# A change to a kernel

A Trainium2 kernel in Tile. Each change is traced through the code before it is run; then its result is given, and at the end why.

## The inputs

From the reference program:

~~~python
D_MODEL = 1024
BATCH = 1
SEQ = 256
DEPTH = 2
D_FF = 2816
NORM_EPS = 1e-5
CONV_W = 3
HEAD_SIZE = 64
N_HEADS = D_MODEL // HEAD_SIZE
D_DECAY_LORA = 64
D_AAA_LORA = 64
D_MV_LORA = 32
D_GATE_LORA = 160
GN_EPS = 64e-5
N_MIX = 6
N_CONV = (DEPTH + 1) // 2
N_RWKV = DEPTH // 2
N_VRES = max(N_RWKV - 1, 0)
kernel_name = "hybrid_shortconv_rwkv7_macaron"
_drawn_inputs = setup_inputs
def setup_inputs(seed: int = 0) -> dict:
    key = jax.random.key(seed)
    ks = iter(jax.random.split(key, 40))
    nrm = lambda shape, scale: jax.random.normal(next(ks), shape, jnp.float32) * scale
    uni = lambda shape, lo, hi: jax.random.uniform(next(ks), shape, jnp.float32, lo, hi)
    D, F, H, N = D_MODEL, D_FF, N_HEADS, HEAD_SIZE
    R = N_RWKV
    return {
        "x": nrm((BATCH, SEQ, D), 1.0),
        "norm_g": 1.0 + nrm((DEPTH, 3, D), 0.02),
        "final_g": 1.0 + nrm((D,), 0.02),
        "ffn_w_gu": nrm((DEPTH, 2, D, 2 * F), D ** -0.5),
        "ffn_w_d": nrm((DEPTH, 2, F, D), F ** -0.5),
        "conv_w_in": nrm((N_CONV, D, 3 * D), D ** -0.5),
        "conv_w": nrm((N_CONV, CONV_W, D), CONV_W ** -0.5),
        "conv_w_out": nrm((N_CONV, D, D), D ** -0.5),
        "rwkv_mu": uni((R, N_MIX, D), 0.0, 1.0),
        "rwkv_w_rkv": nrm((R, 3, D, D), D ** -0.5),
        "rwkv_w0": uni((R, D), -5.0, 1.0),
        "rwkv_w1": nrm((R, D, D_DECAY_LORA), D ** -0.5),
        "rwkv_w2": nrm((R, D_DECAY_LORA, D), 0.1 * D_DECAY_LORA ** -0.5),
        "rwkv_a0": nrm((R, D), 0.1),
        "rwkv_a1": nrm((R, D, D_AAA_LORA), D ** -0.5),
        "rwkv_a2": nrm((R, D_AAA_LORA, D), 0.1 * D_AAA_LORA ** -0.5),
        "rwkv_g1": nrm((R, D, D_GATE_LORA), D ** -0.5),
        "rwkv_g2": nrm((R, D_GATE_LORA, D), D_GATE_LORA ** -0.5),
        "rwkv_k_k": 0.85 + nrm((R, D), 0.02),
        "rwkv_k_a": 1.0 + nrm((R, D), 0.02),
        "rwkv_r_k": nrm((R, H, N), 0.1),
        "rwkv_ln_w": 1.0 + nrm((R, D), 0.02),
        "rwkv_ln_b": nrm((R, D), 0.02),
        "rwkv_w_o": nrm((R, D, D), D ** -0.5),
        "rwkv_v0": 1.0 + nrm((N_VRES, D), 0.1),
        "rwkv_v1": nrm((N_VRES, D, D_MV_LORA), D ** -0.5),
        "rwkv_v2": nrm((N_VRES, D_MV_LORA, D), 0.1 * D_MV_LORA ** -0.5),
    }
def setup_inputs(seed=0):
    import zlib
    import numpy as np
    out = dict(_drawn_inputs(seed))
    spreads = {}
    factors = {'final_g': 21.532,
     'rwkv_w1': 8.0,
     'rwkv_w2': 8.0,
     'rwkv_a0': 2.925,
     'rwkv_a1': 4.096,
     'rwkv_a2': 3.281,
     'rwkv_k_k': 200.0,
     'rwkv_k_a': 6.442,
     'rwkv_ln_w': 58.918,
     'rwkv_ln_b': 61.254}
    for name, (base, spread) in spreads.items():
        noise = np.random.default_rng([zlib.crc32(name.encode()), seed]).standard_normal(out[name].shape)
        drawn = base * np.exp(spread * noise) if base else spread * noise
        out[name] = __import__('jax').numpy.asarray(drawn.astype(out[name].dtype))
    for name, factor in factors.items():
        out[name] = (out[name] * factor).astype(out[name].dtype)
    return out
~~~

## The kernel

This version passes the check below. Parts that the changes do not touch are left out, as marked.

~~~python
from collections import deque
from contextlib import ExitStack, contextmanager, nullcontext
from types import SimpleNamespace
import concourse.bass as bass
import concourse.tile as tile
from concourse import mybir
from concourse._compat import with_exitstack
from concourse.masks import make_identity
F32 = mybir.dt.float32
F32R = mybir.dt.float32r
AF = mybir.ActivationFunctionType
ALU = mybir.AluOpType
AX = mybir.AxisListType
T = 256
D = 1024
F = 2816
H = 16
KT = D // 128
FT = F // 128
KAPPA = 0.6065306597126334
class Trunk:
    def __init__(self, ctx, tc, bufs):
        self.tc, self.nc = tc, tc.nc
        nc = tc.nc
        self.const = ctx.enter_context(tc.tile_pool(name="const", bufs=1))
        self.rwp = ctx.enter_context(tc.tile_pool(name="rwp", bufs=1))
        self.front = ctx.enter_context(tc.tile_pool(name="front", bufs=1))
        self.dram = ctx.enter_context(tc.tile_pool(name="dram", bufs=1, space=bass.MemoryType.DRAM))
        self.parts, self.to_part, self.to_split, self.to_store = {}, deque(), deque(), deque()
        self.trp = ctx.enter_context(tc.tile_pool(name="trp", bufs=2, space=bass.MemoryType.PSUM))
        self.turn = False
        self.raw_bufs, self.hi_bufs, self.lo_bufs = bufs
        self.fixed = self.const.tile([128, 1298], F32, name="fixed")
# ... lines 34 to 36 left out
        self.x = self.const.tile([128, 2, D], F32, name="x")
        self.nhalf = self.fixed_cols(8)
        nc.gpsimd.memset(self.nhalf, -0.5)
    def load(self, dst, src):
        return self.tc.keep_in_program_order(self.nc.sync.dma_start(dst, src))
    def mm(self, out, lhsT, rhs):
        self.tc.keep_in_program_order(self.nc.tensor.matmul(out, lhsT, rhs, start=True, stop=True))
    def tp(self, out, in_):
        self.tc.keep_in_program_order(self.nc.tensor.transpose(out=out, in_=in_, identity=self.ident))
    def fixed_cols(self, n):
        c0 = self.fixed_used
        self.fixed_used += n
        return self.fixed[:, c0:c0 + n]
    @contextmanager
    def wide_weights(self):
        with self.tc.tile_pool(name="wp", bufs=1, reuse_waits="tile") as self.wp:
            yield
    @contextmanager
    def banks(self, **bufs):
        with self.tc.tile_pool(name="ps", bufs=1, space=bass.MemoryType.PSUM, reuse_waits="tile") as ps:
            self.ps, self.bank_bufs = ps, bufs
            self.mm_tags = deque(bufs)
            yield
    def bank(self, tag, name=None):
        return self.ps.tile([128, 512], F32, tag=tag, name=name or tag, bufs=self.bank_bufs[tag])
    def mm_bank(self, name):
        self.mm_tags.rotate(-1)
        return self.bank(self.mm_tags[-1], name)
    def tr_bank(self, name):
        return self.trp.tile([128, 512], F32, tag="tr", name=name, bufs=2)
    def weights(self, src, shape, name, between=()):
        nc = self.nc
        raw = self.wp.tile(shape, F32, tag="raw", name="raw_" + name, bufs=self.raw_bufs)
        hi = self.wp.tile(shape, F32R, tag="whi", name="hi_" + name, bufs=self.hi_bufs)
        lo = self.wp.tile(shape, F32R, tag="wlo", name="lo_" + name, bufs=self.lo_bufs)
# ... lines 72 to 84 left out
    def product(self, out, xh, xl, wh, wl, start, stop, keep=lambda z: z):
        mm = self.nc.tensor.matmul
        keep(mm(out, xh, wh, start=start, stop=False))
        keep(mm(out, xh, wl, start=False, stop=False))
        keep(mm(out, xl, wh, start=False, stop=stop))
    def split(self, hi, lo, src, keep=lambda z: z):
        keep(self.nc.scalar.copy(hi, src))
        keep(self.nc.vector.tensor_tensor(lo, src, hi.bitcast(F32), ALU.subtract))
    def wide(self, shape, name, tag="xg", bufs=3):
        return self.front.tile(shape, F32, name=name, tag=tag, bufs=bufs)
    def bcast_row(self, row, name):
        g = self.wide([128, D], name, "g", 1)
        for h in range(2):
            hs = slice(h * 512, h * 512 + 512)
            self.load(g[:, hs], row[hs].partition_broadcast(128))
        return g
    def halves(self, t):
        nc, pool = self.nc, self.front
        junk = self.wide([128, D], "junk")
        ss = pool.tile([128, 3], F32, name="ss", tag="ss", bufs=2)
        used = []
        def half(h, c0=0, n=512):
            hs = slice(h * 512 + c0, h * 512 + c0 + n)
            i = len(used)
            used.append(nc.scalar.activation(junk[:, hs], self.x[:, t, hs], AF.Square, accum_out=ss[:, i:i + 1]))
        def rstd():
            ms = pool.tile([128, 2], F32, name="ms", tag="ms", bufs=2)
            if len(used) == 3:
                nc.vector.tensor_tensor(ss[:, 0:1], ss[:, 0:1], ss[:, 1:2], ALU.add)
            n = len(used) - 1
            nc.vector.tensor_scalar(ms[:, 0:1], ss[:, 0:1], 1.0 / D, 1e-5, op0=ALU.mult, op1=ALU.add)
            nc.vector.scalar_tensor_tensor(ms[:, 1:2], ss[:, n:n + 1], 1.0 / D, ms[:, 0:1], ALU.mult, ALU.add)
            rs = pool.tile([128, 1], F32, name="rs", tag="rs", bufs=4)
            self.last_rs = nc.gpsimd.tensor_tensor(rs, ms[:, 1:2], self.nhalf[:, 0:1], ALU.pow)
            return rs
        return half, rstd
    def norm_T(self, g, first=None):
        nc = self.nc
        xh = self.front.tile([128, KT, T], F32R, name="xh")
        xl = self.front.tile([128, KT, T], F32R, name="xl")
# ... lines 125 to 166 left out
    def norm_rows(self):
# ... lines 168 to 171 left out
        after = SimpleNamespace(first=None, late=deque())
        after.ready = [self.narrow(("k", 0, i), "k") for i in range(3)]
        def turn(t):
            out = []
            for h in range(2):
                out.append(self.tr_bank("hT"))
                for j in range(4):
                    nc.tensor.transpose(out=out[h][:, j * 128:(j + 1) * 128],
                                        in_=xn[t][:, h * 512 + j * 128:h * 512 + (j + 1) * 128], identity=self.ident)
            return out
# ... lines 182 to 194 left out
        after.turn = turn
        return step, after
    def project_out(self, ah, al, kt, w_out, alpha, groups, step, out, beside=True, kc=2):
        nc = self.nc
        acc = [[self.mm_bank(f"acc{t}{h}") for h in range(2)] for t in range(2)]
# ... lines 200 to 236 left out
    def ffn_weights(self, w_gu, c=0, kh=0, between=()):
        between = between or (lambda: None,) * (c == 0 and kh == 1)
        wv = w_gu.rearrange("(k p) f -> p k f", p=128)
        return self.weights(tuple(wv[:, 4 * kh:4 * kh + 4, u * F + c * 256:u * F + c * 256 + 256] for u in range(2)),
                            [128, 4, 2, 256], "gu", between)
    def conv_weights(self, w_in, c=0, kh=0):
        between = (lambda: None,) * (c == 0 and kh == 1)
        wv = w_in.rearrange("(k p) f -> p k f", p=128)[:, 4 * kh:4 * kh + 4]
        if c < 4:
            return self.weights(tuple(wv[:, :, u * D + c * 256:u * D + c * 256 + 256] for u in (1, 2)),
                                [128, 4, 2, 256], "ci", between)
        return self.weights(wv[:, :, c * 512 - 4 * 512:c * 512 - 3 * 512], [128, 4, 512], "ci")
    def inner_part(self, normed, ps, ws, t, ks, keep):
        wh, wl = (z.rearrange("p k u f -> p k (u f)") if len(z.shape) == 4 else z for z in ws)
        ts = slice(t * 128, t * 128 + 128)
        for k in ks:
            self.product(ps, normed.xh[:, k, ts], normed.xl[:, k, ts], wh[:, k % 4], wl[:, k % 4],
                         k == 0, k == KT - 1, keep)
# ... lines 255 to 267 left out
    def ffn(self, normed, w_gu, w_d, follow, beside=True, first=0):
        nc, tc = self.nc, self.tc
        with tc.tile_pool(name="ffn", bufs=1, side="right", reuse_waits="tile") as pool, \
                (nullcontext() if normed.ps else self.banks(mm=6)):
            rstd = normed.rstd
            ah = pool.tile([128, FT, T], F32R, name="ah")
            al = pool.tile([128, FT, T], F32R, name="al")
            if normed.ps:
                normed.ready.extend(self.ffn_weights(w_gu, 1, kh) for kh in range(2))
            for c in range(FT // 2):
# ... lines 278 to 282 left out
                for t in range(2):
                    s = pool.tile([128, 256], F32, name="s", tag="s", bufs=2)
# ... lines 285 to 287 left out
                    a = pool.tile([128, 256], F32, name="a", tag="a", bufs=2)
# ... lines 289 to 296 left out
    def conv(self, normed, w_in, cw, w_out, follow):
        nc, tc = self.nc, self.tc
        with tc.tile_pool(name="conv", bufs=1, reuse_waits="tile") as pool, self.banks(mm=6):
            rstd = normed.rstd
            uh = pool.tile([128, KT, T], F32R, name="uh")
            ul = pool.tile([128, KT, T], F32R, name="ul")
            cT = pool.tile([128, KT, T], F32, name="cT")
            project = lambda c: self.inner(normed, "ci", lambda c, kh: self.conv_weights(w_in, c, kh), c)
            for c in range(4):
# ... lines 306 to 308 left out
                for t in range(2):
                    s = pool.tile([128, 256], F32, name="s", tag="s", bufs=2)
                    nc.scalar.activation(s, ps[t][:, 0:256], AF.Copy, scale=rstd[t])
                    z = pool.tile([128, 256], F32, name="z", tag="z", bufs=2)
# ... lines 313 to 316 left out
                for j in range(2):
                    k = 2 * c + j
                    nc.vector.tensor_scalar(cT[:, k], pt[:, j], cw[:, 2, k:k + 1], None, op0=ALU.mult)
                    nc.vector.scalar_tensor_tensor(cT[:, k, 1:], pt[:, j, :T - 1], cw[:, 1, k:k + 1], cT[:, k, 1:],
                                                   ALU.mult, ALU.add)
                    nc.vector.scalar_tensor_tensor(cT[:, k, 2:], pt[:, j, :T - 2], cw[:, 0, k:k + 1], cT[:, k, 2:],
                                                   ALU.mult, ALU.add)
            for c in range(2):
                self.part_some(1)
                ps = project(4 + c)
                b = pool.tile([128, 2, 512], F32, name="b", tag="b", bufs=2)
                for t in range(2):
                    nc.scalar.activation(b[:, t], ps[t], AF.Copy, scale=rstd[t])
                for i in range(2):
                    pt = self.tr_bank("bT").rearrange("p (j t) -> p j t", j=2)
                    for t in range(2):
                        for j in range(2):
                            jj = 2 * i + j
                            nc.tensor.transpose(out=pt[:, j, t * 128:t * 128 + 128],
                                                in_=b[:, t, jj * 128:jj * 128 + 128], identity=self.ident)
                    ks = slice(4 * c + 2 * i, 4 * c + 2 * i + 2)
                    u = pool.tile([128, 2, T], F32, name="u", tag="u", bufs=2)
                    nc.vector.tensor_tensor(u, pt, cT[:, ks], ALU.mult)
                    self.split(uh[:, ks], ul[:, ks], u)
            step, out = follow()
            self.project_out(uh, ul, KT, w_out, 1.0, [1, 1, 2], step, out)
        return out
    def channel_vectors(self, rows, src_list):
# ... lines 345 to 347 left out
        for src in src_list:
            s = src.rearrange("m (k p) -> (m k) p", p=128)
            self.load(v[r0:r0 + s.shape[0]], s)
            r0 += s.shape[0]
        pt = self.tr_bank("cvT")
        nc.tensor.transpose(out=pt[:, :rows], in_=v, identity=self.ident[:rows, :rows])
        vT = self.fixed_cols(rows)
        nc.vector.tensor_copy(vT, pt[:, :rows])
        return vT
    def wkv_constants(self):
        nc = self.nc
        sel = nc.gpsimd.affine_select
        def tri(op):
            m = self.fixed_cols(64)
            nc.gpsimd.memset(m, 1.0)
            for e in range(2):
                r = slice(64 * e, 64 * e + 64)
                sel(out=m[r], in_=m[r], pattern=[[1, 64]], base=0, channel_multiplier=-1, compare_op=op, fill=0.0)
            return m
        self.masks = self.fixed[:, self.fixed_used:self.fixed_used + 128]
        self.strict = tri(ALU.is_gt)
        self.incl = tri(ALU.is_ge)
        self.eye = self.fixed_cols(64)
        nc.gpsimd.tensor_tensor(self.eye, self.incl, self.strict, ALU.subtract)
        self.lev = {}
        for l in (1, 2, 4, 8, 16):
            self.lev[l] = m = self.fixed_cols(64 if l == 1 else 128)
            nc.gpsimd.memset(m, 0.0)
            for e in range(2):
                r = slice(64 * e, 64 * e + 64)
                me = m[r] if l == 1 else m[r, 64 * e:64 * e + 64]
                v = me.rearrange("p (b h r) -> p b h r", h=2, r=l)[:, :, 0]
                nc.gpsimd.memset(v, 1.0)
                nb = 32 // l
                sel(out=v, in_=v, pattern=[[-2 * l, nb], [0, l]], base=-l, channel_multiplier=1,
                    compare_op=ALU.is_ge, fill=0.0)
                sel(out=v, in_=v, pattern=[[2 * l, nb], [0, l]], base=2 * l - 1, channel_multiplier=-1,
                    compare_op=ALU.is_ge, fill=0.0)
                sel(out=me, in_=me, pattern=[[-1, 64]], base=0, channel_multiplier=1,
                    compare_op=ALU.not_equal, fill=1.0)
        self.lev1T = self.fixed_cols(64)
        nc.vector.transpose(self.lev1T, self.lev[1])
        self.cum = self.fixed_cols(128)
        nc.gpsimd.memset(self.cum, 0.0)
        for e in range(2):
            r = slice(64 * e, 64 * e + 64)
            nc.gpsimd.tensor_copy(self.cum[r, r], self.incl[r])
        pt = self.tr_bank("count")
        ones = self.fixed_cols(8)
        nc.gpsimd.memset(ones, 1.0)
        nc.tensor.matmul(pt[:, 0:8], self.cum, ones, start=True, stop=True)
        self.decay = self.fixed_cols(8)
        for i, (m, a) in enumerate(((-KAPPA / 2, 0.0), (KAPPA / 2, 0.0), (-KAPPA / 2, KAPPA / 2))):
            nc.vector.tensor_scalar(self.decay[:, i:i + 1], pt[:, i:i + 1], m, a, op0=ALU.mult, op1=ALU.add)
    def wkv_static(self, pool):
        nc = self.nc
        self.xfix, self.p32 = [], []
        for i in range(2):
            xfix = pool.tile([128, 4, 64], F32, name=f"xfix{i}")
            p32 = pool.tile([128, 4, 64], F32, name=f"p32{i}")
            for z in (xfix, p32):
                nc.gpsimd.tensor_copy(z, self.eye.unsqueeze(1).broadcast_to([128, 4, 64]))
            self.xfix.append(xfix)
            self.p32.append(p32)
    @staticmethod
    def tokens(z, c, e):
        return z[64 * c:64 * c + 64].rearrange("p (q e j) -> p q e j", e=2, j=64)[:, :, e]
    def wkv_inverse(self, pool, u, par):
        nc = self.nc
        x0, p32 = self.xfix[par], self.p32[par]
        all4 = lambda m: m.unsqueeze(1).broadcast_to([128, 4, 64])
        src = None
        def ready(l):
            old = x0 if l == 1 else src[:, :, 1]
            xr = pool.tile([128, 4, 2, 64], F32, name=f"xr{par}", bufs=1) if l > 1 else None
            def rest():
                if l > 2:
                    n = 2 if l < 32 else 1
                    nc.scalar.copy(xr[:, :, 0:n], src[:, :, 0:n])
                elif l == 2:
                    nc.gpsimd.tensor_tensor(xr[:, :, 0], x0, all4(self.lev1T), ALU.mult)
                    nc.scalar.copy(xr[:, :, 1], src[:, :, 1])
            if l < 32:
                pb = pool.tile([128, 4, 64], F32, name=f"pb{par}", bufs=1)
                nc.vector.transpose(pb, old)
                rest()
                if l == 1:
                    nc.vector.tensor_tensor(pb, pb, all4(self.lev[l]), ALU.mult)
                else:
                    pd = pool.tile([128, 4, 2, 64], F32, name=f"pd{par}", bufs=1)
                    nc.vector.tensor_tensor(pd, pb.unsqueeze(2).broadcast_to([128, 4, 2, 64]),
                                            self.lev[l].rearrange("p (e m) -> p e m", e=2).unsqueeze(1).broadcast_to([128, 4, 2, 64]), ALU.mult)
                    pb = pd
            else:
                pb = p32
                for e in range(2):
                    lo, hi = slice(64 * e, 64 * e + 32), slice(64 * e + 32, 64 * e + 64)
                    nc.vector.transpose(pb[hi, :, 0:32], old[lo, :, 32:64])
                rest()
            return pb, xr
        pb, xr = ready(1)
        yield
        for l in (1, 2, 4, 8, 16, 32):
            i0, i1 = 0 if l > 1 else 1, 2 if l < 32 else 1
            src = self.bank("xr").rearrange("p (q i m) -> p q i m", q=4, i=2)
            for q in range(4):
                if 1 < l < 32:
                    self.mm(src[:, q], pb[:, q].rearrange("p e m -> p (e m)"), xr[:, q])
                    continue
                for e in range(2):
                    re = slice(64 * e, 64 * e + 64)
                    rhs = x0[re, q].unsqueeze(1) if l == 1 else xr[re, q, 0:i1]
                    self.mm(src[re, q, i0:i1], pb[re, q], rhs)
            yield
            if l < 32:
                pb, xr = ready(2 * l)
            else:
                u["tt"] = pool.tile([128, 2, 2, 64], F32, name="tt", bufs=2)
                nc.scalar.copy(u["tt"].rearrange("p c q m -> p (c q) m"), src[:, :, 0])
            yield
    def wkv_chunk(self, pool, u, c, first, nxt, y):
        nc = self.nc
        ar, bkt, br, tt, hvu, pc = u["ar"], u["bkt"], u["br"], u["tt"], u["hvu"][c], u["pc"][:, :, c]
        if first:
            for e in range(2):
                nc.gpsimd.memset(hvu[64 * e:64 * e + 64, :, e], 0.0)
        ps = self.bank("ch").rearrange("p (i q m) -> p i q m", i=4, q=2)
        both = [(p, e, slice(64 * e, 64 * e + 64), slice(64 - 64 * e, 128 - 64 * e)) for p in range(2) for e in range(2)]
        halves = both[0:2]
        for p, e, re, ro in both:
            self.mm(ps[re, 0, p], ar[:, c, p, e, 0], hvu[:, p, e])
        for p, e, re, ro in both:
            self.mm(ps[ro, 2, p], ar[:, c, p, e, 1], hvu[:, p, e])
        yield
        rc = pool.tile([128, 2, 64], F32, name="rc", bufs=1)
        nc.scalar.copy(rc, ps[:, 0])
        if nxt is not None and not first:
            hp = pool.tile([128, 2, 64], F32, name="hp", bufs=1)
            for _, e, re, ro in halves:
                nc.gpsimd.tensor_tensor(hp[re], hvu[re, :, e], pc[re].unsqueeze(2).broadcast_to([64, 2, 64]), ALU.mult)
        yield
        for p, e, re, ro in both:
            self.mm(ps[re, 1, p], tt[re, c, p], rc[re, p])
        yield
        for _, e, re, ro in halves:
            (nc.vector.tensor_copy, nc.scalar.copy)[e](hvu[re, :, e], ps[re, 1])
        for _, e, re, ro in halves:
            nc.scalar.copy(self.tokens(y, c, e), ps[ro, 2])
        yield
        if nxt is not None:
            for p, e, re, ro in both:
                self.mm(ps[re, 3, p], bkt[:, c, p, e], hvu[:, p, e])
        for p, e, re, ro in both:
            self.mm(ps[ro, 0, p], br[re, c, p], hvu[re, p, e])
        yield
        if nxt is not None:
            for _, e, re, ro in halves if first else ():
                nc.vector.tensor_tensor(nxt[re, :, e], ps[re, 3], pc[re].unsqueeze(2).broadcast_to([64, 2, 64]), ALU.mult)
            for p, e, re, ro in both:
                if not first:
                    nc.vector.scalar_tensor_tensor(nxt[re, p, e], ps[re, 3, p], pc[re, p:p + 1], hp[re, p], ALU.mult,
                                                   ALU.add)
        for _, e, re, ro in halves:
            yv = self.tokens(y, c, e)
            nc.vector.tensor_tensor(yv, ps[ro, 0], yv, ALU.add)
        yield
    def part_later(self, key, src):
        self.to_part.append((key, src))
    def part_some(self, n):
        nc = self.nc
        while self.to_store:
            key, hl = self.to_store.popleft()
            self.parts[key] = self.dram.tile([128, 2, 512], F32, name="parts_%d" % len(self.parts))
# ... lines 521 to 527 left out
        for _ in range(min(n, len(self.to_part))):
# ... lines 529 to 533 left out
    def part_tile(self, name):
        return self.rwp.tile([128, 2, 512], F32, tag="hl", name=name, bufs=8)
    def narrow(self, key, name):
        hl = self.part_tile("hl_" + name)
        self.load(hl, self.parts[key])
        return hl[:, 0].bitcast(F32R), hl[:, 1].bitcast(F32R)
# ... lines 540 to 557 left out
    def rwkv(self, normed, g, mu, wa1, prm, follow, w_gu, ctx):
        nc, tc = self.nc, self.tc
        with tc.tile_pool(name="rwkv", bufs=1, side="right", reuse_waits="tile") as cp:
            xs = {n: [cp.tile([128, KT, T], F32R, name=f"x{n}{p}") for p in "hl"] for n in "rv"}
            xs["k"] = [self.front.tile([128, KT, T], F32R, name="x" + p) for p in "hl"]
            gT = cp.tile([128, 2, T], F32, name="gT")
            g2 = self.wide([128, D], "g2a", "g", 1), cp.tile([128, 256], F32, name="g2b")
            rows = {}
            def row_tile(q, *names):
                tl = self.wide([128, len(names), 256], "rows")
                for i, n in enumerate(names):
                    self.load(tl[:, i], prm[n][q * 256:q * 256 + 256].partition_broadcast(128))
                    rows[q, n] = tl[:, i]
            def row_loads():
                row_tile(0, "k_k", "k_a", "r_k")
                row_tile(0, "ln_w", "ln_b")
                self.load(g2[0], prm["g2"][0:128])
                for j in range(4):
                    self.load(g2[1][32 * j:32 * j + 32], prm["g2"][128:160, 256 * j:256 * j + 256])
            lora = []
            for n in "wa":
                lT = cp.tile([65, T], F32, name=n + "T")
                o = cp.tile([65, D], F32, name=n + "2")
                lora.append((lT, o))
            krv = {}
            def project(q, n, bank, keep=lambda z: z):
                xh, xl = xs[n]
                at = {}
                def run(k0, ws):
# ... lines 587 to 596 left out
                    if k0 == KT - 2:
                        krv[q, n] = cp.tile([128, 2, 256], F32, name="p" + n, bufs=3 if n == "v" else 2)
# ... lines 599 to 602 left out
            with tc.tile_pool(name="rwkvA", bufs=1, reuse_waits="tile") as pool, self.banks(mm=6):
                P = [p for q in (1, 2, 3) for n in "krv" for p in project(q, n, "pj", self.tc.keep_in_program_order)]
                loaded = {}
                def ahead():
                    for i in range(4):
                        loaded[i] = [self.narrow(P[i][0][0], "n")]
# ... lines 609 to 612 left out
            def first_weights():
                for kh in range(2):
                    parts = [cp.tile([128, 4, 2, 256], F32, name=f"w{kh}{p}", tag=f"x{'rv'[kh]}{p}") for p in "hl"]
                    first.append([z.bitcast(F32R) for z in parts])
                    for k in (0, 2):
                        for u in range(2):
                            yield ("gu", 4 * kh + k, u), [z[:, k:k + 2, u] for z in parts]
            ctx.enter_context(self.banks(G=1, xr=1, ch=1, fin=1, pj=2))
            with tc.tile_pool(name="rwkvB", bufs=1, reuse_waits="tile") as pool:
# ... lines 622 to 624 left out
    def rwkv_inputs(self, pool, normed, g, mu, wa1, prm, xs, lora, gT, project, row_loads, ahead):
        nc = self.nc
        hT = pool.tile([128, KT, T + 1], F32, name="hT")
        nc.gpsimd.memset(hT[:, :, 0:1], 0.0)
        for lT, _ in lora:
# ... lines 630 to 633 left out
        xx = pool.tile([128, KT, T], F32, name="xx")
        def here(t, banks):
            for h, pt in enumerate(banks):
                for j in range(4):
                    k, out = 4 * h + j, slice(1 + t * 128, 129 + t * 128)
                    if h + t < 2:
                        nc.scalar.activation(hT[:, k, out], pt[:, j * 128:j * 128 + 128], AF.Copy, scale=g[:, k:k + 1])
                    else:
                        nc.vector.tensor_scalar(hT[:, k, out], pt[:, j * 128:j * 128 + 128], g[:, k:k + 1], None,
                                                op0=ALU.mult)
        def less(t):
            ts = slice(t * 128, t * 128 + 128)
            nc.vector.tensor_tensor(xx[:, :, ts], hT[:, :, ts], h0[:, :, ts], ALU.subtract)
        def adapt(t, ks):
            for k in ks:
                for i, w in enumerate(wa1[k // 4]):
                    t0 = t * 128 + 1 - i
                    keep(nc.tensor.matmul(wa[:, t * 128:t * 128 + 128], w[:, k % 4], hT[:, k, t0:t0 + 128],
                                          start=i + k == 0, stop=i == 1 and k == KT - 1))
        def mix(i, k0, n):
            m = pool.tile([128, n, T], F32, name="xs", bufs=3)
            for k in range(k0, k0 + n):
                nc.vector.scalar_tensor_tensor(m[:, k - k0], xx[:, k], mu[:, i, k:k + 1], h0[:, k],
                                               ALU.mult, ALU.add)
            return m
        wg = pool.tile([128, KT, 256], F32, name="l5")
        pg = [self.mm_bank("l") for _ in range(2)]
        def gate_weights():
            self.load(wg[:, :, 0:160], prm["g1"].rearrange("(k p) n -> p k n", p=128))
            for j in range(1, 4):
                nc.gpsimd.tensor_copy(wg[:, :, 128 + 32 * j:160 + 32 * j], wg[:, :, 128:160])
        def gate():
            for k0 in range(0, KT, 2):
                m = mix(5, k0, 2)
                for j in range(2):
                    for i, z in enumerate(pg):
                        keep(nc.tensor.matmul(z[:, 0:T], wg[:, k0 + j, i * 128:i * 128 + 128], m[:, j], start=k0 + j == 0,
                                              stop=k0 + j == KT - 1))
        steps = [(k0, n, *p) for n in "krv" for k0, p in zip(range(0, KT, 2), project(0, n, "mm", keep))]
        parts, ws, runs = {}, deque(), deque()
        row_loads()
        for i, n in enumerate("wa"):
            self.load(lora[i][1][0:64], prm[n + "2"])
            self.load(lora[i][1][64:65], prm[n + "0"])
        def weights(m):
            if m < len(steps):
                ws.append([self.narrow(z, steps[m][1]) for z in steps[m][2]])
        with self.tc.manual_schedule(engines={mybir.EngineType.Activation, mybir.EngineType.DVE}):
            here(0, normed.banks)
            ws.extend([z] for z in normed.ready)
# ... lines 684 to 691 left out
            for m in range(len(steps) + 2):
                if m < len(steps):
                    k0, n = steps[m][0:2]
                    hi, lo = (z[:, k0:k0 + 2] for z in xs[n])
                    parts[m] = hi, lo, mix(dict(k=1, r=0, v=2)[n], k0, 2)
                    nc.scalar.copy(parts[m][0], parts[m][2])
                    weights(m + 3)
                if m == 2:
                    nc.scalar.activation(lora[0][0][0:64], wa[0:64, 0:T], AF.Tanh)
                    nc.scalar.copy(lora[1][0][0:64], wa[64:128, 0:T])
                if m == 9:
                    gate_weights()
                if 0 <= m - 2:
                    deque(runs.popleft())
                if 0 <= m - 1 < len(steps):
                    hi, lo, z = parts.pop(m - 1)
                    nc.vector.tensor_tensor(lo, z, hi.bitcast(F32), ALU.subtract)
                    runs.append(steps[m - 1][3](ws.popleft()))
                    next(runs[-1])
            gate()
            ahead()
            for i, z in enumerate(pg):
                nc.scalar.activation(gT[:, i], z[:, 0:T], AF.Tanh, scale=0.5)
                nc.vector.tensor_scalar(gT[:, i], gT[:, i], 0.5, 0.5, op0=ALU.mult, op1=ALU.add)
    def rwkv_heads(self, pool, prm, krv, lora, gT, g2, rows, row_tile, P, loaded, follow,
                   first_weights, first):
        nc = self.nc
        tt, stt = nc.vector.tensor_tensor, nc.vector.scalar_tensor_tensor
        hd = lambda z: z.rearrange("p (h j) -> p h j", j=64)
        bc = lambda z: z.unsqueeze(2).broadcast_to([128, 4, 64])
        T2 = lambda name, b=1: pool.tile([128, 256], F32, name=name, bufs=b)
        s4 = lambda name, b=2: pool.tile([128, 4], F32, name=name, bufs=b)
        us, o = [], {}
        keep = self.tc.keep_in_program_order
        def front(n):
            q, t = divmod(n, 2)
            ts, cs = slice(t * 128, t * 128 + 128), slice(q * 256, q * 256 + 256)
            u = dict(bon=s4("bon", 4), hvu=[])
            us.append(u)
            k, r = (krv[q, i][:, t] for i in "kr")
            P, iP, PP, kk, b, am, rt = (T2(i) for i in ("P", "iP", "PP", "kk", "b", "am", "rt"))
            sa = pool.tile([128, 2, 256], F32, name="sa")
            z = self.tr_bank("z").rearrange("p (i n) -> p i n", i=2)
            for i, (lT, w2) in enumerate(lora):
                self.mm(z[:, i], lT[:, ts], w2[:, cs])
            yield
            nc.gpsimd.tensor_tensor(kk, k, rows[q, "k_k"], ALU.mult)
# ... lines 739 to 744 left out
            yield
            cp = self.tr_bank("cum")
            self.mm(cp[:, 0:256], self.cum, s)
            yield
            ss, rn = s4("ss4"), s4("rn4")
# ... lines 750 to 752 left out
            yield
            tt(PP, cp[:, 0:256], s, ALU.subtract)
            nc.scalar.activation(P, cp[:, 0:256], AF.Exp, scale=-KAPPA / 2, bias=self.decay[:, 0:1])
            nc.scalar.activation(PP, PP, AF.Exp, scale=-KAPPA / 2, bias=self.decay[:, 2:3])
            yield
            nc.gpsimd.tensor_tensor(rt, r, P, ALU.mult)
            tt(hd(kk), hd(kk), bc(rn), ALU.mult)
            yield
            stt(b, a, 1.0, kk, ALU.add, ALU.mult)
            stt(PP, kk, -1.0, PP, ALU.mult, ALU.mult)
            yield
            nc.scalar.activation(iP, cp[:, 0:256], AF.Exp, scale=KAPPA / 2, bias=self.decay[:, 1:2])
            stt(b, b, 0.5, iP, ALU.mult, ALU.mult)
            stt(iP, am, 0.5, iP, ALU.mult, ALU.mult)
            nc.gpsimd.tensor_tensor(am, r, am, ALU.mult)
            nc.gpsimd.tensor_tensor(am, am, rows[q, "r_k"], ALU.mult)
            yield
            x0 = self.xfix[n % 2]
            ar = u["ar"] = pool.tile([128, 2, 2, 2, 2, 64], F32, name="ar", bufs=3)
            bkt = u["bkt"] = pool.tile([128, 2, 2, 2, 64], F32, name="bkt", bufs=3)
            br = u["br"] = pool.tile([128, 2, 2, 64], F32, name="br", bufs=3)
            bk = pool.tile([128, 2, 2, 2, 64], F32, name="bk")
            for pair, put in (((PP, rt), lambda re, e, j: ar[re, :, :, e, j]),
                              ((b, iP), lambda re, e, j: bk[re, :, :, j ^ e])):
                pt = self.tr_bank("wT").rearrange("p (i q t) -> p i q t", i=2, q=2)
                for j, src in enumerate(pair):
                    for p in range(2):
                        self.tp(pt[:, j, p], src[:, p * 128:p * 128 + 128])
                yield
                pv = pt.rearrange("p i q (c s) -> p i c q s", c=2)
                for j in range(2):
                    for e in range(2):
                        re = slice(64 * e, 64 * e + 64)
                        nc.scalar.copy(put(re, e, j), pv[re, j])
                yield
            f = lambda z: z.rearrange("p c q t -> p (c q) t")
            by4 = lambda m, n=64: m.unsqueeze(1).broadcast_to([64, 4, n])
            for e in range(2):
                re, ro = slice(64 * e, 64 * e + 64), slice(64 - 64 * e, 128 - 64 * e)
                g = (self.tr_bank("G1") if e else self.bank("G")).rearrange("p (c q s t) -> p c q s t", c=2, q=2, s=2)
                for c in range(2):
                    for p in range(2):
                        self.mm(g[:, c, p], bk[re, c, p], ar[re, c, p, e])
                yield
                nc.vector.copy_predicated(x0[re], by4(self.strict[re]).bitcast(mybir.dt.uint32), f(g[re, :, :, 0]))
                if e == 1:
                    u["inv"] = inverse(n)
                    next(u["inv"])
                    yield
                nc.vector.tensor_tensor(ar[ro, :, :, e].rearrange("p c q s t -> p (c q) (s t)"),
                                        g[ro].rearrange("p c q s t -> p (c q) (s t)"), by4(self.masks[ro], 128), ALU.mult)
                nc.vector.tensor_tensor(f(br[re]), f(g[re, :, :, 1]), by4(self.incl[re]), ALU.mult)
                for c in range(2):
                    nc.scalar.copy(bkt[re, c, :, e], self.tokens(b, c, e))
                    nc.scalar.copy(bkt[ro, c, :, e], self.tokens(iP, c, e))
                yield
            cp = self.bank("G", "PT")[:, 0:256]
            for p in range(2):
                self.tp(cp[:, p * 128:p * 128 + 128], P[:, p * 128:p * 128 + 128])
            u["pc"] = s4("pc", 3).rearrange("p (q c) -> p q c", q=2)
            nc.scalar.copy(u["pc"], cp.rearrange("p (q c s) -> p q c s", q=2, c=2)[:, :, :, 63])
            nc.vector.tensor_reduce(u["bon"], hd(am), AX.X, ALU.add)
            nc.vector.tensor_scalar(u["bon"], u["bon"], 0.5, None, op0=ALU.mult)
            yield
        def inverse(n):
            q, t = divmod(n, 2)
            for i, _ in enumerate(self.wkv_inverse(pool, us[n], n % 2)):
                if i in (6, 8):
                    c = i // 2 - 3
                    h = pool.tile([128, 2, 2, 64], F32, name="hvu", bufs=6)
                    for e in range(2):
                        nc.scalar.copy(h[64 - 64 * e:128 - 64 * e, :, e], self.tokens(krv[q, "v"][:, t], c, e))
                    us[n]["hvu"].append(h)
                yield
        def chain(n):
            u = us[n]
            u["y"] = T2("y", 2)
            for c in range(2):
                nxt = u["hvu"][1] if c == 0 else us[n + 1]["hvu"][0] if n % 2 == 0 else None
                yield from self.wkv_chunk(pool, u, c, n % 2 == 0 and c == 0, nxt, u["y"])
        def finish(n):
            q, t = divmod(n, 2)
            ts, cs = slice(t * 128, t * 128 + 128), slice(q * 256, q * 256 + 256)
            u, v, y = us[n], krv[q, "v"][:, t], us[n]["y"]
            s1, s2, rn = s4("s1"), s4("s2"), s4("rn4b")
            bv = T2("bv")
            nc.vector.tensor_reduce(s1, hd(y), AX.X, ALU.add)
            nc.vector.tensor_scalar(s1, s1, 1.0 / 64, None, op0=ALU.mult)
            tt(hd(y), hd(y), bc(s1), ALU.subtract)
            yield
            nc.scalar.activation(bv, y, AF.Square)
            yield
            nc.vector.tensor_reduce(s2, hd(bv), AX.X, ALU.add)
            nc.vector.tensor_scalar(s2, s2, 1.0 / 64, 64e-5, op0=ALU.mult, op1=ALU.add)
            nc.gpsimd.tensor_tensor(rn, s2, self.nhalf[:, 0:4], ALU.pow)
            nc.gpsimd.tensor_tensor(hd(bv), hd(v), bc(u["bon"]), ALU.mult)
            nc.gpsimd.tensor_tensor(bv, bv, rows[q, "ln_b"], ALU.add)
            yield
            gp = self.bank("fin", "g")[:, 0:256]
            qs = slice(32 * q, 32 * q + 32)
            keep(nc.tensor.matmul(gp, gT[:, 0, ts], g2[0][:, cs], start=True, stop=False))
            keep(nc.tensor.matmul(gp, gT[qs, 1, ts], g2[1][qs], start=False, stop=True))
            yield
            tt(hd(y), hd(y), bc(rn), ALU.mult)
            tt(y, y, rows[q, "ln_w"], ALU.mult)
            yield
            tt(y, y, bv, ALU.add)
            tt(y, y, gp, ALU.mult)
            yield
            if t == 0:
                o[q] = [pool.tile([128, 2, T], F32R, name="o" + p, bufs=3) for p in "hl"]
            pt = self.bank("fin", "oT").rearrange("p (k t) -> p k t", k=4)[:, 0:2]
            for j in range(2):
                self.tp(pt[:, j], y[:, j * 128:(j + 1) * 128])
            yield
            self.split(o[q][0][:, :, ts], o[q][1][:, :, ts], pt)
            yield
        def out_steps(q, order, banks=("pj",), step=None):
            ws = {}
            def run(t, h, new):
                if new:
                    ws[h] = new
                ts, hs = slice(t * 128, t * 128 + 128), slice(h * 512, h * 512 + 512)
                ps = self.bank(banks[h % len(banks)])
                oh, ol = o[q]
                for j, (wh, wl) in enumerate(ws[h]):
                    if j == 1:
                        yield
                    self.product(ps, oh[:, j, ts], ol[:, j, ts], wh, wl, j == 0, j == 1, keep)
                tt(self.x[:, t, hs], self.x[:, t, hs], ps, ALU.add)
                if step:
                    posts.append(step(t, h))
# ... lines 885 to 888 left out
        O = [out_steps(q, by_h) for q in range(3)]
        counts = [21, 10, 7, 10, 8, 10, 4, 12, 6, 8]
        step, after = follow()
        posts = deque()
        tail = out_steps(3, by_t, step=step)
        todo = deque(P + O[0] + O[1] + O[2] + tail)
        sources = deque((i, z, None) for i, (src, _) in enumerate(todo) for z in src if i >= len(loaded))
        done = [0, len(loaded)]
        def feed():
            if done[0] >= len(P):
                for j, z in enumerate(first_weights):
                    sources.insert(2 * j, (None, *z))
            while sources and (done[1] < 8 or sources[0][2]):
                i, key, to = sources.popleft()
                if to:
                    for j in range(2):
                        self.load(to[j], self.parts[key][:, j].rearrange("p (k n) -> p k n", k=2))
                else:
                    loaded.setdefault(i, []).append(self.narrow(key, "n"))
                    done[1] += 1
        def filler():
            if now:
                src, run = now.pop()
                next(run)
                done[0] += 1
                done[1] -= (2, 1, 0)[len(src)]
            else:
                src, run = todo.popleft()
                run = run(loaded.pop(done[0], []))
                next(run)
                now.append((src, run))
# ... lines 920 to 932 left out
        for _ in range(scores[0][5].count("F")):
# ... lines 934 to 954 left out
        after.ps = [self.bank(tag, f"gu{t}") for t, tag in enumerate(("G", "xr"))]
        def inner(t, k):
            self.inner_part(after, after.ps[t], first[k // 2], t, range(2 * k, 2 * k + 2), keep)
# ... lines 958 to 980 left out
    def before(emit, then):
        emit()
        return then()
    fw = lambda i, j: lambda: k.ffn_weights(ffn_w_gu[i, j])
    def load_x(t, h):
        hs = slice(h * 512, h * 512 + 512)
        k.load(k.x[:, t, hs], x[0, t * 128:t * 128 + 128, hs])
# ... lines 988 to 1023 left out
_INS = ['x', 'norm_g', 'final_g', 'ffn_w_gu', 'ffn_w_d', 'conv_w_in', 'conv_w', 'conv_w_out', 'rwkv_mu', 'rwkv_w_rkv',
        'rwkv_w0', 'rwkv_w1', 'rwkv_w2', 'rwkv_a0', 'rwkv_a1', 'rwkv_a2', 'rwkv_g1', 'rwkv_g2', 'rwkv_k_k', 'rwkv_k_a',
        'rwkv_r_k', 'rwkv_ln_w', 'rwkv_ln_b', 'rwkv_w_o']
def kernel(**inputs):
# ... lines 1028 to 1032 left out
    for name in _INS:
        a = np.ascontiguousarray(inputs[name])
        arrays[f"in_{name}_dram"] = a
        args.append(nc.dram_tensor(f"in_{name}_dram", a.shape, mybir.dt.from_np(a.dtype), kind="ExternalInput").ap())
    args.append(nc.dram_tensor("out_0_dram", (1, T, D), F32, kind="ExternalOutput").ap())
# ... lines 1038 to 1042 left out
~~~

## The check

Each version is built for the chip and then run in the instruction-level simulator with its race detector on. The run must end, and the outputs must be finite and agree with the reference within bounds. A version can fail by a data race, a semaphore race, a deadlock, NaN or inf, wrong values, a read of memory that it has not written, or a refusal by the build. The simulator fills memory that was never written with NaN and refuses most reads of bytes that still belong to an earlier tile. Tile gives a tile its slot at its first write; tiles of one tag take their slots in the order in which the code first writes them, while other ready work may be reordered; a deadlock over slots is found when the kernel is built.

## Change 1, to the kernel above

~~~diff
--- before.py
+++ after.py
@@ -371,11 +371,11 @@
         nc.gpsimd.tensor_tensor(self.eye, self.incl, self.strict, ALU.subtract)
         self.lev = {}
         for l in (1, 2, 4, 8, 16):
-            self.lev[l] = m = self.fixed_cols(64 if l == 1 else 128)
+            self.lev[l] = m = self.fixed_cols(64)
             nc.gpsimd.memset(m, 0.0)
             for e in range(2):
                 r = slice(64 * e, 64 * e + 64)
-                me = m[r] if l == 1 else m[r, 64 * e:64 * e + 64]
+                me = m[r]
                 v = me.rearrange("p (b h r) -> p b h r", h=2, r=l)[:, :, 0]
                 nc.gpsimd.memset(v, 1.0)
                 nb = 32 // l
@@ -412,58 +412,57 @@
     @staticmethod
     def tokens(z, c, e):
         return z[64 * c:64 * c + 64].rearrange("p (q e j) -> p q e j", e=2, j=64)[:, :, e]
-    def wkv_inverse(self, pool, u, par):
+    def wkv_inverse(self, pool, u, par, shared):
         nc = self.nc
         x0, p32 = self.xfix[par], self.p32[par]
         all4 = lambda m: m.unsqueeze(1).broadcast_to([128, 4, 64])
+        all2 = lambda m: m.unsqueeze(1).broadcast_to([128, 2, 64])
         src = None
         def ready(l):
-            old = x0 if l == 1 else src[:, :, 1]
+            old = (x0[:, 0::2], x0[:, 1::2]) if l == 1 else [z[:, :, 1] for z in src]
             xr = pool.tile([128, 4, 2, 64], F32, name=f"xr{par}", bufs=1) if l > 1 else None
             def rest():
-                if l > 2:
-                    n = 2 if l < 32 else 1
-                    nc.scalar.copy(xr[:, :, 0:n], src[:, :, 0:n])
-                elif l == 2:
+                for o in range(2) if l > 1 else ():
+                    i = slice(0, 1 if l == 32 else 2) if l > 2 else slice(1, 2)
+                    nc.scalar.copy(xr[:, o::2, i], src[o][:, :, i])
+                if l == 2:
                     nc.gpsimd.tensor_tensor(xr[:, :, 0], x0, all4(self.lev1T), ALU.mult)
-                    nc.scalar.copy(xr[:, :, 1], src[:, :, 1])
             if l < 32:
                 pb = pool.tile([128, 4, 64], F32, name=f"pb{par}", bufs=1)
-                nc.vector.transpose(pb, old)
+                if l == 1:
+                    nc.vector.transpose(pb, x0)
+                else:
+                    for o in range(2):
+                        nc.vector.transpose(pb[:, o::2], old[o])
                 rest()
-                if l == 1:
-                    nc.vector.tensor_tensor(pb, pb, all4(self.lev[l]), ALU.mult)
-                else:
-                    pd = pool.tile([128, 4, 2, 64], F32, name=f"pd{par}", bufs=1)
-                    nc.vector.tensor_tensor(pd, pb.unsqueeze(2).broadcast_to([128, 4, 2, 64]),
-                                            self.lev[l].rearrange("p (e m) -> p e m", e=2).unsqueeze(1).broadcast_to([128, 4, 2, 64]), ALU.mult)
-                    pb = pd
+                nc.vector.tensor_tensor(pb, pb, all4(self.lev[l]), ALU.mult)
             else:
                 pb = p32
                 for e in range(2):
                     lo, hi = slice(64 * e, 64 * e + 32), slice(64 * e + 32, 64 * e + 64)
-                    nc.vector.transpose(pb[hi, :, 0:32], old[lo, :, 32:64])
+                    for o in range(2):
+                        nc.vector.transpose(pb[hi, o::2, 0:32], old[o][lo, :, 32:64])
                 rest()
             return pb, xr
         pb, xr = ready(1)
         yield
         for l in (1, 2, 4, 8, 16, 32):
             i0, i1 = 0 if l > 1 else 1, 2 if l < 32 else 1
-            src = self.bank("xr").rearrange("p (q i m) -> p q i m", q=4, i=2)
+            half = lambda z: z.rearrange("p (q i m) -> p q i m", q=2, i=2)
+            src = half(self.bank("xr")[:, 0:256]), half(shared)
             for q in range(4):
-                if 1 < l < 32:
-                    self.mm(src[:, q], pb[:, q].rearrange("p e m -> p (e m)"), xr[:, q])
-                    continue
                 for e in range(2):
-                    re = slice(64 * e, 64 * e + 64)
+                    to = e ^ (q % 2 if 1 < l < 32 else 0)
+                    re, out = slice(64 * e, 64 * e + 64), slice(64 * to, 64 * to + 64)
                     rhs = x0[re, q].unsqueeze(1) if l == 1 else xr[re, q, 0:i1]
-                    self.mm(src[re, q, i0:i1], pb[re, q], rhs)
+                    self.mm(src[q % 2][out, q // 2, i0:i1], pb[re, q], rhs)
             yield
             if l < 32:
                 pb, xr = ready(2 * l)
             else:
                 u["tt"] = pool.tile([128, 2, 2, 64], F32, name="tt", bufs=2)
-                nc.scalar.copy(u["tt"].rearrange("p c q m -> p (c q) m"), src[:, :, 0])
+                for o in range(2):
+                    nc.scalar.copy(u["tt"][:, :, o], src[o][:, :, 0])
             yield
     def wkv_chunk(self, pool, u, c, first, nxt, y):
         nc = self.nc
@@ -722,6 +721,7 @@
         T2 = lambda name, b=1: pool.tile([128, 256], F32, name=name, bufs=b)
         s4 = lambda name, b=2: pool.tile([128, 4], F32, name=name, bufs=b)
         us, o = [], {}
+        shared = self.bank("fin")
         keep = self.tc.keep_in_program_order
         def front(n):
             q, t = divmod(n, 2)
@@ -772,8 +772,7 @@
             bkt = u["bkt"] = pool.tile([128, 2, 2, 2, 64], F32, name="bkt", bufs=3)
             br = u["br"] = pool.tile([128, 2, 2, 64], F32, name="br", bufs=3)
             bk = pool.tile([128, 2, 2, 2, 64], F32, name="bk")
-            for pair, put in (((PP, rt), lambda re, e, j: ar[re, :, :, e, j]),
-                              ((b, iP), lambda re, e, j: bk[re, :, :, j ^ e])):
+            for pair, own in (((PP, rt), True), ((b, iP), False)):
                 pt = self.tr_bank("wT").rearrange("p (i q t) -> p i q t", i=2, q=2)
                 for j, src in enumerate(pair):
                     for p in range(2):
@@ -781,27 +780,34 @@
                 yield
                 pv = pt.rearrange("p i q (c s) -> p i c q s", c=2)
                 for j in range(2):
-                    for e in range(2):
-                        re = slice(64 * e, 64 * e + 64)
-                        nc.scalar.copy(put(re, e, j), pv[re, j])
+                    if own:
+                        for e in range(2):
+                            re = slice(64 * e, 64 * e + 64)
+                            nc.scalar.copy(ar[re, :, :, e, j], pv[re, j])
+                    else:
+                        nc.scalar.copy(bk[:, :, :, j], pv[:, j])
                 yield
             f = lambda z: z.rearrange("p c q t -> p (c q) t")
-            by4 = lambda m, n=64: m.unsqueeze(1).broadcast_to([64, 4, n])
-            for e in range(2):
-                re, ro = slice(64 * e, 64 * e + 64), slice(64 - 64 * e, 128 - 64 * e)
-                g = (self.tr_bank("G1") if e else self.bank("G")).rearrange("p (c q s t) -> p c q s t", c=2, q=2, s=2)
-                for c in range(2):
-                    for p in range(2):
-                        self.mm(g[:, c, p], bk[re, c, p], ar[re, c, p, e])
-                yield
-                nc.vector.copy_predicated(x0[re], by4(self.strict[re]).bitcast(mybir.dt.uint32), f(g[re, :, :, 0]))
-                if e == 1:
-                    u["inv"] = inverse(n)
-                    next(u["inv"])
-                    yield
+            by4 = lambda m, n=64: m.unsqueeze(1).broadcast_to([m.shape[0], 4, n])
+            gb, gk = (z.rearrange("p (c q s t) -> p c q s t", c=2, q=2, s=2)
+                      for z in (self.bank("G"), self.tr_bank("G1")))
+            own = [(e, slice(64 * e, 64 * e + 64), slice(64 - 64 * e, 128 - 64 * e)) for e in range(2)]
+            for c in range(2):
+                for p in range(2):
+                    for e, re, ro in own:
+                        self.mm(gb[re, c, p], bk[re, c, p, 0], ar[re, c, p, e])
+                    for e, re, ro in own:
+                        self.mm(gk[ro, c, p], bk[re, c, p, 1], ar[re, c, p, e])
+            yield
+            nc.vector.copy_predicated(x0, by4(self.strict).bitcast(mybir.dt.uint32), f(gb[:, :, :, 0]))
+            u["inv"] = inverse(n)
+            next(u["inv"])
+            yield
+            nc.vector.tensor_tensor(f(br), f(gb[:, :, :, 1]), by4(self.incl), ALU.mult)
+            yield
+            for e, re, ro in own:
                 nc.vector.tensor_tensor(ar[ro, :, :, e].rearrange("p c q s t -> p (c q) (s t)"),
-                                        g[ro].rearrange("p c q s t -> p (c q) (s t)"), by4(self.masks[ro], 128), ALU.mult)
-                nc.vector.tensor_tensor(f(br[re]), f(g[re, :, :, 1]), by4(self.incl[re]), ALU.mult)
+                                        gk[ro].rearrange("p c q s t -> p (c q) (s t)"), by4(self.masks[ro], 128), ALU.mult)
                 for c in range(2):
                     nc.scalar.copy(bkt[re, c, :, e], self.tokens(b, c, e))
                     nc.scalar.copy(bkt[ro, c, :, e], self.tokens(iP, c, e))
@@ -816,7 +822,7 @@
             yield
         def inverse(n):
             q, t = divmod(n, 2)
-            for i, _ in enumerate(self.wkv_inverse(pool, us[n], n % 2)):
+            for i, _ in enumerate(self.wkv_inverse(pool, us[n], n % 2, shared[:, 256:512])):
                 if i in (6, 8):
                     c = i // 2 - 3
                     h = pool.tile([128, 2, 2, 64], F32, name="hvu", bufs=6)
@@ -848,7 +854,7 @@
             nc.gpsimd.tensor_tensor(hd(bv), hd(v), bc(u["bon"]), ALU.mult)
             nc.gpsimd.tensor_tensor(bv, bv, rows[q, "ln_b"], ALU.add)
             yield
-            gp = self.bank("fin", "g")[:, 0:256]
+            gp = shared[:, 0:256]
             qs = slice(32 * q, 32 * q + 32)
             keep(nc.tensor.matmul(gp, gT[:, 0, ts], g2[0][:, cs], start=True, stop=False))
             keep(nc.tensor.matmul(gp, gT[qs, 1, ts], g2[1][qs], start=False, stop=True))
@@ -861,7 +867,7 @@
             yield
             if t == 0:
                 o[q] = [pool.tile([128, 2, T], F32R, name="o" + p, bufs=3) for p in "hl"]
-            pt = self.bank("fin", "oT").rearrange("p (k t) -> p k t", k=4)[:, 0:2]
+            pt = shared[:, 0:256].rearrange("p (k t) -> p k t", k=2)
             for j in range(2):
                 self.tp(pt[:, j], y[:, j * 128:(j + 1) * 128])
             yield
~~~

### Trace

1. Hunks, in order.
- `wkv_constants`: every `self.lev[l]` becomes 64 columns of `fixed`; half e of the mask is `m[r]`.
- `wkv_inverse`: new argument `shared`; `src` becomes a pair of [128,2,2,64] views (bank "xr" columns 0:256 for even q, `shared` for odd q); `pd` and the 128-row matmul are removed; the output half becomes `to`.
- `rwkv_heads`: one tile `shared = self.bank("fin")` for the whole function.
- `front`, transposes: `bk[:, :, :, j]` is filled without `j ^ e`.
- `front`, Gram products: banks "G" (`gb`) and "tr" (`gk`), 64x64 stationaries; x0 and `br` are written on all 128 partitions; the yields change.
- `inverse` passes `shared[:, 256:512]`.
- `finish`: `gp` and `pt` both use `shared[:, 0:256]`.

2. Masks. `me = m[r]` is [64,64] as before, and the `sel` calls are unchanged. `fixed` use falls by 4 x 64 = 256 columns, inside 1298. `all4(self.lev[l])` now has shape [128,4,64] and matches `pb`. Partition half e of the mask holds the block that the old `m[r, 64e:64e+64]` held.

3. What the old 1<l<32 matmul computed. `pd[p,q,e,m] = pb[p,q,m] * lev[p,e,m]` is zero unless e is the half of p. The stationary is therefore block diagonal, and output half e equals `pb[re,q].T @ xr[re,q]`. Input half e goes to output half e. The l=1 and l=32 branches do the same explicitly with `src[re, q, ...]`.

4. New index map. `src[q % 2][out, q // 2]` holds q. The readers use `xr[:, o::2, i] <- src[o][:, :, i]` and `pb[:, o::2] <- old[o]`, so q = 2j+o comes from `src[o][:, j]`, as written. For `tt`, the old flattening gives q = 2c+p. The new `tt[:, :, o] <- src[o][:, :, 0]` gives c = q//2 and p = o, which agrees. For l=2, `i = slice(1,2)`, and slot 0 comes from `x0 * lev1T`. For l=4..16 both slots are copied, and for l=32 slot 0 only. These match the old `rest`. At l=1 the matmuls write slot 1 only (`i0,i1 = 1,2`), and `ready(2)` reads only slot 1.

5. Does the swap `to = e ^ (q % 2 if 1 < l < 32 else 0)` leave data in the wrong half? Even q never swaps. Follow q=1, data of head half 0:
- l=1: `to = e`; result in partitions 0:64.
- `ready(2)`: `pb` and `xr` slot 1 come from partitions 0:64, and slot 0 comes from x0 partitions 0:64. All three belong to head half 0.
- l=2: reads `re` = 0:64, writes 64:128.
- l=4: `pb` and both `xr` slots all came from the same half of `src[1]`, so they sit together at 64:128. This is read as e=1 and written to `to` = 0.
- l=8: 0:64 to 64:128. l=16: 64:128 to 0:64.
- Four swaps restore the position; l=32 has no swap, so `tt[re]` holds head half e.
Both operands always move together. `nc.vector.transpose` works in 32x32 blocks and stays inside its half. The masks of the two halves come from identical `sel` calls, and `p32` starts from `eye`, built the same way per half. The swap is neutral.

6. Is every read part of `src` written? At each level e=0,1 map onto both values of `to`, so all 128 partitions are covered for each q. At l=32 only slot 0 is written and only slot 0 is read. The first access to `shared[:, 256:512]` is the l=1 matmul, a write. `xr[:, o::2]` over o=0,1 covers all four q.

7. Two row tiles in one bank. The Trainium skill, "PSUM — Partial Sum Buffer", states that column tiles may use one bank together, that different row tiles need synchronisation, and that the measured collision is per bank x quadrant. For 1<l<32 the issue order is: q=0 into xr (rows 0 to quadrants 0-1, rows 64 to quadrants 2-3); q=1 into shared (rows 0 to 2-3, rows 64 to 0-1); q=2 and q=3 repeat this. Within one level each bank x quadrant is fed by a single row tile. The row tile changes only between levels, for `shared` at l=1 to 2 and l=16 to 32. There the later matmul reads `pb`, written by the VectorE transpose of the previous level's `shared` output, so a data dependency separates them. At l=32 each `re` is written by transposes from both `old[o]`, which keeps that chain.

8. Gram products. Old bank e: output half e used `bk[re,..., j^e = e]`, so j=0 (b), and half 1-e used j=1 (iP). New: `gb[re] = bk[re,c,p,0].T @ ar[re,c,p,e]` is the b part on `re`; `gk[ro]` is the iP part on `ro`. x0, `br` and `ar[ro,:,:,e]` receive the same values. `gb` quadrants 0-1 are fed only from rows 0, and `gk` quadrants 2-3 only from rows 0. The matmuls read `ar[re,..,e]` and the later write goes to `ar[ro,..,e]`, a disjoint region. `by4` takes `m.shape[0]` = 128 for `self.strict` and `self.incl`. Each instruction has one PSUM tensor input.

9. Accumulation in `shared`. The `gp` group is `start=True` then `start=False`. A `start=True` matmul into columns 256:512 between them would clear the written-bits of the bank on the quadrants it writes, and the second would overwrite there. The two are issued with no yield between them, both under `keep`, and `self.mm` also uses `keep_in_program_order`. No inverse matmul can fall between them.

10. Row tiles around `gp`. Its second matmul uses rows `qs` = 32q:32q+32 and writes all four quadrants of `shared`. An inverse matmul from rows 0:64 or 64:128 into columns 256:512 can be its TensorE neighbour, with no data dependency between them. That is a possible bank conflict. Whether they are adjacent depends on the interleaving driver, whose lines are left out. The `pt` transposes use all 128 rows and wait on `tt(y, y, gp, ALU.mult)` through y.

11. Lifetimes in `shared`. The old "fin" slot forced `gp` to be consumed before "oT" or the next "g" was written, and the "xr" slot did the same for two inverses. Now no slot protects these regions, and the order in which the code writes and reads them decides. Inside one `finish`, `gp` is read before `pt` is written. The bufs=1 "xr" tile is read at the same points as `src[1]`; an interleaving in which two inverses do not overlap keeps `src[1]` intact. Reads by VectorE or ScalarE against TensorE writes within this one tile are serialised by bank.

12. Yields in `front`. Old stretch: per e one after the matmuls and one at the end, plus one at e=1, total 5. New: after the matmuls, after `next(u["inv"])`, after `br`, and one per e, total 5. The count is kept, but the inverse now starts at the second yield, earlier than before. `gk` holds a "tr" slot over four yields, while `gb` is read out before the "PT" tile needs "G". The driver that consumes these yields is left out.

13. Weighing. No printed line gives a certain fault: values match (steps 3-5, 8), reads are covered (6), PSUM bank count is unchanged. Possible faults, ranked: a row-tile conflict in `shared` (step 10), then an ordering or slot fault from the earlier inverse start (12). The riskiest new access is the `gp` accumulation beside inverse matmuls, closed for values by the two adjacent `keep(nc.tensor.matmul(gp, ...))` lines. The forecast is a pass, with a bank conflict as the likeliest failure.

Verdict before the run: it passes the check (chance of passing: 60 in 100).

### Result

The version passed the check.

## Why change 1 passed

A near version failed with a data race:

~~~text
PsumBankConflict: PSUM bank conflict (core 0): PE WRITE(xr_5997) and the earlier PE WRITE(xr_5997) both use PSUM bank 5, partitions 64-95, and nothing orders them: the earlier instruction is PE instruction #3373 and engine PE is only synchronized with PE instructions through #3364. PSUM collision: two Tensor Engine matmuls from different row tiles (stationary operands at SBUF partitions 64 and 0, tiling mode 64x64) write the same PSUM bank quadrant (partitions 64-127 and 64-127) without ordering. The PE array runs different row tiles of one tiling mode concurrently; on trn2 this is NRT error 1004 (PSUM_COLLISION) at 4 or more fp32 columns per matmul and silently wrong sums at 1-2 columns.
[cut]
~~~

From that version to this one (the hunks that bear on the fault; 7 others are left out):

~~~diff
--- before.py
+++ after.py
@@ -444,5 +449,6 @@
         for l in (1, 2, 4, 8, 16, 32):
             i0, i1 = 0 if l > 1 else 1, 2 if l < 32 else 1
-            src = self.bank("xr").rearrange("p (q i m) -> p q i m", q=4, i=2)
+            half = lambda z: z.rearrange("p (q i m) -> p q i m", q=2, i=2)
+            src = half(self.bank("xr")[:, 0:256]), half(shared)
             for q in range(4):
                 for e in range(2):
@@ -450,5 +456,5 @@
                     re, out = slice(64 * e, 64 * e + 64), slice(64 * to, 64 * to + 64)
                     rhs = x0[re, q].unsqueeze(1) if l == 1 else xr[re, q, 0:i1]
-                    self.mm(src[out, q, i0:i1], pb[re, q], rhs)
+                    self.mm(src[q % 2][out, q // 2, i0:i1], pb[re, q], rhs)
             yield
             if l < 32:
~~~

The risk was `to = e ^ (q % 2 if 1 < l < 32 else 0)`, which sends odd q to the other output half. The near version has the same swap with one bank: `self.mm(src[out, q, i0:i1], pb[re, q], rhs)`. There partitions 64:128 of "xr" are written from rows 64 (q=0, e=1) and straight after from rows 0 (q=1, e=0), with no data dependency. The message does not give q, but it names a pair of this kind: stationaries at partitions 64 and 0, both writing partitions 64-127 of `xr_5997`.

The rule comes from the message and from the Trainium skill, "PSUM — Partial Sum Buffer": different row tiles of one tiling mode must not write one bank x quadrant unsynchronised, and disjoint columns do not help.

The swap stands in this version too. It is protected by `src = half(self.bank("xr")[:, 0:256]), half(shared)` and `src[q % 2][out, q // 2, i0:i1]`. Even q go unswapped to "xr" and odd q to `shared`, so within a level each bank x quadrant has one row tile. Within one inverse, the row tile in `shared` changes from l=1 to 2 and from l=16 to 32; there `pb` comes from transposes of `old[o]`, which orders the matmuls. The pass is a simulator result; the chip is not run.

The trace in hindsight. Step 7 decided it: it listed the row tile feeding each bank x quadrant and found one per level, the property the near version lacked. Step 5 showed the swap neutral over four levels. Steps 10, 11 and 12 rested on the left-out driver that interleaves the yields. The pass settles, for this schedule in the simulator, that no conflict arose beside the second `gp` matmul (step 10; the message speaks of row tiles of one tiling mode, and that matmul has 32 rows against 64), that `shared` was not overwritten early (step 11), and that the earlier inverse start caused no slot deadlock (step 12).

To carry over. When a change makes 64-row matmuls write an output half other than their input half, list for each PSUM bank x quadrant the start partition of every stationary operand in issue order. Two different starts of one tiling mode with no data dependency between them need separate banks or quadrants, or a wait or an explicit drain on TensorE between them; separate columns do not help.
